# A change to a kernel

A Trainium2 kernel in Tile. Each change is traced through the code before it is run; then its result is given, and at the end why.

## The inputs

From the reference program:

~~~python
D_MODEL = 1024
BATCH = 1
SEQ = 256
DEPTH = 1
HEAD_DIM = 64
FOX_HEADS = 6
DIL_CONFIGS = ((128, 1), (512, 4), (2048, 16))
DIL_HEADS_PER_GROUP = 2
DIL_GROUPS = len(DIL_CONFIGS)
DIL_HEADS = DIL_HEADS_PER_GROUP * DIL_GROUPS
MEM_HEADS = 4
MEM_LEN = 256
FOX_W = FOX_HEADS * HEAD_DIM
DIL_W = DIL_HEADS * HEAD_DIM
MEM_W = MEM_HEADS * HEAD_DIM
N_BRANCHES = 3
QBLK = 128
DBLK = 128
T5_BUCKETS = 32
T5_MAX_EXACT = T5_BUCKETS // 2
T5_MAX_DISTANCE = 2048
N_EXPERTS = 32
TOP_K = 4
D_FF_EXPERT = D_MODEL
SWIGLU_LIMIT = 7.0
SWIGLU_ALPHA = 1.702
EBLK = 128
LN_EPS = 1e-5
DEEPNORM_ALPHA = (2 * DEPTH) ** 0.25
DEEPNORM_BETA = (8 * DEPTH) ** -0.25
OFF_FOX_QKV = 0
OFF_FOX_F = OFF_FOX_QKV + 3 * FOX_W
OFF_DIL_QKV = OFF_FOX_F + FOX_HEADS
OFF_MEM_Q = OFF_DIL_QKV + 3 * DIL_W
OFF_GATES = OFF_MEM_Q + MEM_W
D_IN = OFF_GATES + N_BRANCHES * D_MODEL
kernel_name = 'hybrid_fox_dilated_mem_moe_block'
~~~

The reference program's inputs, by name, type and shape:

~~~text
x: float32 [1, 256, 1024]
mem: float32 [1, 256, 1024]
w_in: float32 [1, 1024, 5638]
b_fgate: float32 [1, 6]
t5_bias: float32 [32, 6]
w_mem_kv: float32 [1, 1024, 512]
w_br_fox: float32 [1, 384, 1024]
w_br_dil: float32 [1, 384, 1024]
w_br_mem: float32 [1, 256, 1024]
w_out: float32 [1, 1024, 1024]
ln1_g: float32 [1, 1024]
ln1_b: float32 [1, 1024]
w_router: float32 [1, 1024, 32]
b_router: float32 [1, 32]
w_exp_in: float32 [1, 32, 1024, 2048]
b_exp_in: float32 [1, 32, 2048]
w_exp_out: float32 [1, 32, 1024, 1024]
b_exp_out: float32 [1, 32, 1024]
ln2_g: float32 [1, 1024]
ln2_b: float32 [1, 1024]
~~~

## The kernel

This version passes the check below. Parts that the changes do not touch are left out, as marked.

~~~python
import math
from contextlib import ExitStack
import numpy as np
import concourse.bass as bass
import concourse.tile as tile
from concourse import mybir
from concourse.bass import ds
from concourse._compat import with_exitstack
F32 = mybir.dt.float32
F32R = mybir.dt.float32r
BF16 = mybir.dt.bfloat16
I32 = mybir.dt.int32
AF = mybir.ActivationFunctionType
ALU = mybir.AluOpType
AX = mybir.AxisListType
PSUM = bass.MemoryType.PSUM
DRAM = bass.MemoryType.DRAM
P = 128
T = 256
D = 1024
KD = D // P
HD = 64
NE = 32
TOPK = 4
C = 64
FF = 1024
NEG = -1e30
ALPHA = 2.0 ** 0.25
EPS = 1e-5
LIMIT = 7.0
SWA = 1.702
SHIFT = 1000.0
DILS = (1, 4, 16)
GB = 2
LASTK = 2
CI, CIO, CSEL, CSUM, CUS, CI2 = 0, 128, 256, 288, 320, 448
CNU, CM, COH, CEND = 448, 704, 960, 1344
# ... lines 38 to 59 left out
def group_rows():
    g = np.zeros((3, 6), np.float32)
    for h in range(6):
        g[h // 2, h] = 1.0
    return g
@with_exitstack
def block_kernel(ctx: ExitStack, tc: tile.TileContext, x, xT, memT, w_in, b_fgate, t5, w_mem_kv, w_br, w_out,
                 ln, ln1c, w_router, b_router, w1, b1, w2, b2, cst, grp, out):
    nc = tc.nc
    kp = lambda ap: ap.rearrange("(k p) f -> p k f", p=P)
    more_, extra_ = [], []
    const = ctx.enter_context(tc.tile_pool(name="const", bufs=1))
    slots = ctx.enter_context(tc.tile_pool(name="slots", bufs=1))
    dram = ctx.enter_context(tc.tile_pool(name="dram", bufs=1, space=DRAM))
    def slot(i, k, f):
        pool = {"m": more_, "e": extra_}.get(i[0], slots)
        pool = pool[0] if isinstance(pool, list) else pool
        t = pool.tile([P, {"h": 2048, "e": 2048, "w": 1024}.get(i[0], 4096)], F32, tag=i, name="slot_" + i)
        return t[:, 0:k * f].rearrange("p (k f) -> p k f", k=k)
    c2 = const.tile([P, CI2], F32, name="c2")
    ident, IOTA, SEL = c2[:, CI:CIO], c2[:, CIO:CSEL], c2[:, CSEL:CSUM]
    lnc = const.tile([P, 2, KD], F32, name="lnc")
    zn_hi = const.tile([P, 2, D], F32R, name="zn_hi")
    zn_lo = const.tile([P, 2, D], F32R, name="zn_lo")
    gate = const.tile([P, 2, NE], F32, name="gate")
    posx = const.tile([P, 2, NE], F32, name="posx")
    gov = const.tile([P, 2, NE], F32, name="gov")
    over = const.tile([P, 1], I32, name="over")
    sel_bf = const.tile([P, NE], BF16, name="sel_bf")
    b1s = const.tile([P, 2 * FF], BF16, name="b1s")
    b2s = const.tile([P, D], BF16, name="b2s")
    lns = const.tile([P, D], BF16, name="lns")
    s = const.tile([P, 2, GB, C], F32R, name="s")
    def places(b):
        for tt in range(2):
            i = nc.vector.tensor_tensor(
                s[:, tt], IOTA[:, None, 0:C].to_broadcast([P, GB, C]),
                posx[:, tt, b * GB:(b + 1) * GB, None].to_broadcast([P, GB, C]), op=ALU.is_equal)
        return i.ins
    pacc_s = ctx.enter_context(ExitStack())
    with ExitStack() as s1:
        s5 = s1.enter_context(ExitStack())
        pp = s5.enter_context(tc.tile_pool(name="pp", bufs=3, space=PSUM))
        s2 = s1.enter_context(ExitStack())
        pa = s2.enter_context(tc.tile_pool(name="pa", bufs=1, space=PSUM))
        at = s2.enter_context(tc.tile_pool(name="at", bufs=2))
        cs = at.tile([P, CEND - CI2], F32, name="cs", bufs=1)
        CONST = lambda a, b: cs[:, a - CI2:b - CI2]
        NU, MASK = CONST(CNU, CM), CONST(CM, COH)
        tab = at.tile([35, 6], F32, name="tab", bufs=1)
        bf_b = at.tile([P, 6], F32, name="bf_b", bufs=1)
        n_raw, n_w = [0], [0]
        def split(src, hi, lo):
            w = slot(f"w{n_raw[0] % 4}", *src.shape[1:])
            n_raw[0] += 1
            nc.sync.dma_start(w, src)
            nc.scalar.copy(hi, w)
            nc.vector.tensor_sub(lo, w, hi.bitcast(F32))
        def halves(i):
            v = slot(i, 2 * KD, T).rearrange("p (s k) f -> p s k f", s=2)
            return v, lambda u, k: v[:, u, k].bitcast(F32R)
        def load_x(v, src, k0, k1):
            split(src[:, k0:k1], v[:, 0, k0:k1].bitcast(F32R), v[:, 1, k0:k1].bitcast(F32R))
        def weights(src, ring, step=2, before=None):
            pieces = []
            k, f = src.shape[1:]
            for i in range(0, k, step):
                if before:
                    before(i, i + step)
                v = slot(f"h{ring[n_w[0] % len(ring)]}", 2 * step, f).rearrange("p (s k) f -> p s k f", s=2).bitcast(F32R)
                n_w[0] += 1
                split(src[:, i:i + step], v[:, 0], v[:, 1])
                pieces.append(v)
            return lambda u, k: pieces[k // step][:, u, k % step]
        EARLY, LATE = (4, 5, 6, 7, 0, 1, 2, 3), (4, 5, 6, 7)
        def product(ps, a, b, ca, cb, ks, first=True, last=True):
            for j, k in enumerate(ks):
                for i, (u, v) in enumerate(((0, 0), (0, 1), (1, 0))):
                    nc.tensor.matmul(ps, a(u, k)[:, ca], b(v, k)[:, cb], start=first and i + j == 0,
                                     stop=last and i == 2 and j == len(ks) - 1)
        def cols(i, n=P):
            return slice(i * n, (i + 1) * n)
        def tokens(xt, w, c0, n, tt, name):
            ps = pp.tile([P, 512], F32, tag="pp", name=name)
            product(ps[:, :n], xt, w, cols(tt), slice(c0, c0 + n), range(KD))
            return ps
        def qk(xt, w, c0, n, scale, name, rev=False):
            t = at.tile([P, 3, T], F32, tag="qk", name=name, bufs=4)
            for b in range(n):
                ps = pp.tile([P, 512], F32, tag="pp", name=name)
                product(ps[:, :T], w, xt, slice(c0 + b * P, c0 + (b + 1) * P), slice(0, T), range(KD))
                if rev:
                    nc.vector.tensor_scalar_mul(t[:, b, ::-1], ps[:, :T], 0.125)
                elif scale:
                    nc.scalar.mul(t[:, b, :], ps[:, :T], 0.125)
                else:
                    nc.vector.tensor_copy(t[:, b, :], ps[:, :T])
            return t
# ... lines 158 to 169 left out
        v_m = at.tile([P, 2, 384], F32, tag="v", name="v_m", bufs=3)
        for tt in range(2):
# ... lines 172 to 176 left out
        pt = pa.tile([P, 512], F32, tag="po", name="po_t")
        nc.tensor.matmul(pt[0:6, :384], tab, CONST(COH, CEND)[0:35], start=True, stop=True)
        tw = at.tile([P, 2, 384], F32, tag="s", name="tw", bufs=3)[0:6, 0]
        nc.vector.tensor_copy(tw, pt[0:6, :384])
        td = dram.tile([6, 384], F32, name="td")
        nc.scalar.dma_start(td, tw)
        toep = at.tile([P, 6, T], F32, name="toep", bufs=1)
        nc.scalar.dma_start(toep, bass.AP(tensor=td.tensor, offset=td.offset, ap=[[1, P], [384, 6], [1, T]]))
        CAUSAL, TURNED, ALL = ((0, 0), (1, 0), (1, 1)), ((0, 0), (0, 1), (1, 0)), ((0, 0), (0, 1), (1, 0), (1, 1))
        def rows(blocks):
            n = [sum(q == i for q, _ in blocks) * P for i in range(2)]
            return (0, n[0]), (n[0], n[0] + n[1])
        def scores(qt_, kt_, pr, blocks, name):
            sc = pa.tile([P, 2, 512], F32, tag="sc", name=name)
            for j in range(2):
                r = slice(j * HD, (j + 1) * HD)
                for q, (a, b) in enumerate(rows(blocks)):
                    nc.tensor.matmul(sc[:, j, a:b], qt_[r, pr, q * P:(q + 1) * P], kt_[r, pr, 0:b - a], start=True, stop=True)
            return sc
        def exps(sc, blocks, bias, name, s=None):
            st = at.tile([P, 3, 4], F32, tag="st", name="st_" + name, bufs=5)
            p = at.tile([P, 2, 512], F32, tag="p", name="p_" + name, bufs=4)
# ... lines 199 to 203 left out
            else:
                if s is None:
                    s = at.tile([P, 2, 384], F32, tag="s", name="s_" + name, bufs=3)
# ... lines 207 to 218 left out
        def weighted(p, blocks, sc4, v, vc, pr, name):
# ... lines 220 to 223 left out
            pT = at.tile([P, 2, 512], F32, tag="pT", name="pT_" + name, bufs=2)
            for j in range(2):
                for q, (a, b) in enumerate(rows(blocks)):
                    nc.vector.tensor_scalar_mul(p[:, j, a:b], p[:, j, a:b], sc4[:, 2 * j + q:2 * j + q + 1])
                pt = pa.tile([P, 512], F32, tag="pt", name="pt_" + name, bufs=2)
# ... lines 229 to 234 left out
            po = pa.tile([P, 512], F32, tag="po", name="po_" + name)
# ... lines 236 to 240 left out
            if blocks is TURNED:
                o = at.tile([P, T], F32, tag="o", name="o_" + name)
# ... lines 243 to 248 left out
        for pr in range(2):
            p, st = exps(scores(q_m, k_m, pr, ALL, "sc_m"), ALL, None, "m")
            rd = at.tile([P, 4], F32, tag="rd", name="rd", bufs=1)
# ... lines 252 to 254 left out
        v_f = at.tile([P, 2, 384], F32, tag="v", name="v_f", bufs=3)
        z = at.tile([P, 4, 2, 6], F32, tag="z", name="z", bufs=1)
        for tt in range(2):
# ... lines 258 to 264 left out
        logf = at.tile([P, 2, 4, NE], F32, tag="logf", name="logf", bufs=1)
        nc.gpsimd.memset(logf, 0.0)
        for tt in range(2):
# ... lines 268 to 272 left out
        po = pa.tile([P, 512], F32, tag="po", name="po_c")
        lf = [logf[:, tt].rearrange("p a b -> p (a b)") for tt in range(2)]
        nc.tensor.matmul(po[:, 0:T], lf[0], NU, start=True, stop=False)
        nc.tensor.matmul(po[:, P:T], lf[1], NU[:, 0:P], start=False, stop=True)
        ckf = at.tile([P, T], F32, tag="o", name="ckf")
        nc.vector.tensor_copy(ckf, po[:, 0:T])
        ckp = at.tile([P, T], BF16, name="ckp", bufs=1)
        pt = pa.tile([P, 512], F32, tag="pt", name="pt_c", bufs=2)
        for q in range(2):
            nc.tensor.transpose(pt[:, 32 * q:32 * (q + 1)], ckf[0:32, q * P:(q + 1) * P], ident[0:32, 0:32])
        cq = at.tile([P, 64], F32, tag="cq", name="cq", bufs=1)
        nc.vector.tensor_copy(cq, pt[:, 0:64])
        parts(nc.vector, ckf, ckp)
        for pr in range(3):
            dec = at.tile([P, 2, 384], F32, tag="s", name="dec", bufs=3)
            ck = pa.tile([P, 2, T], F32, tag="pt", name="pt_d", bufs=2)
# ... lines 289 to 291 left out
            for j in range(2):
                h = 2 * pr + j
                for q, (a, b) in enumerate(rows(CAUSAL)):
                    nc.vector.scalar_tensor_tensor(dec[:, j, a:b], ck[:, j, 0:b - a], cq[:, 32 * q + h:32 * q + h + 1],
                                                   MASK[:, 2 * P - b + a:2 * P], op0=ALU.subtract, op1=ALU.add)
            p, st = exps(scores(q_f, k_f, pr, CAUSAL, "sc_f"), CAUSAL, lambda j, q, a, b: dec[:, j, a:b], "f", dec)
            rd = at.tile([P, 4], F32, tag="rd", name="rd", bufs=1)
            nc.vector.reciprocal(rd, st[:, 2])
            weighted(p, CAUSAL, rd, v_f, pr * P, pr, "f")
        q_d = qk(xTs, weights(w_in["dq"], EARLY), 0, 3, True, "q_d", rev=True)
        k_d = qk(xTs, weights(w_in["dk"], EARLY), 0, 3, False, "k_d")
        wv = weights(w_in["dv"], EARLY)
        v_d = at.tile([P, 2, 384], F32, tag="v", name="v_d", bufs=3)
        dil = []
        lse = at.tile([P, 6, 12], F32, tag="lse", name="lse", bufs=1)
        for g in range(3):
            p, st = exps(scores(q_d, k_d, g, TURNED, "sc_d"), TURNED,
                         lambda j, q, a, b: toep[:, 2 * g + j, q * P:q * P + b - a], "d")
            dil.append((p, st))
            if g < 2:
                ps = tokens(xTs, wv, 0, 384, g, "ps_v")
                nc.scalar.copy(v_d[:, g, :], ps[:, :384])
            else:
                wg = weights(w_in["g0"], LATE)
                gate0 = slot("h3", 4, T)
                for m in range(4):
                    ps = pp.tile([P, 512], F32, tag="pp", name="ps_g")
                    product(ps[:, :T], wg, xTs, cols(m), slice(0, T), range(KD))
                    nc.scalar.activation(gate0[:, m], ps[:, :T], AF.Sigmoid)
            nc.vector.tensor_copy(lse[:, 0, 4 * g:4 * g + 4], st[:, 2])
            nc.vector.tensor_copy(lse[:, 1, 4 * g:4 * g + 4], st[:, 0])
        nc.scalar.activation(lse[:, 2], lse[:, 0], AF.Ln)
        nc.vector.tensor_add(lse[:, 1], lse[:, 1], lse[:, 2])
        mg = at.tile([P, 3, 4], F32, tag="mg", name="mg", bufs=1)
# ... lines 326 to 331 left out
        nc.vector.tensor_add(mg[:, 1], mg[:, 1], lse[:, 3, 8:12])
        nc.vector.reciprocal(mg[:, 2], mg[:, 1])
        nc.vector.reciprocal(lse[:, 4], lse[:, 0])
        nc.vector.tensor_mul(lse[:, 4], lse[:, 4], lse[:, 3])
        for g in range(3):
# ... lines 337 to 340 left out
        TILES = {"reuse_waits": "tile"}
        s5.close()
        more_.append(ctx.enter_context(tc.tile_pool(name="more", bufs=1, **TILES)))
        p3 = s1.enter_context(tc.tile_pool(name="p3", bufs=2, side="right", **TILES))
        s3 = s1.enter_context(ExitStack())
        s4 = s1.enter_context(ExitStack())
        pg = s4.enter_context(tc.tile_pool(name="pg", bufs=1, **TILES))
        pz = s3.enter_context(tc.tile_pool(name="pz", bufs=8, space=PSUM, **TILES))
        def bank(name):
            return pz.tile([P, 512], F32, tag="z", name=name)
        xs = p3.tile([P, 2, D], F32, name="xs", bufs=1)
        nc.gpsimd.dma_start(xs, x.rearrange("(t p) d -> p t d", p=P))
        br_b = p3.tile([P, NE], F32, name="br_b", bufs=1)
        nc.gpsimd.dma_start(br_b, b_router.partition_broadcast(P))
        wrb = p3.tile([P, 2, KD, NE], F32, name="wrb", bufs=1)
        nc.gpsimd.dma_start(wrb[:, 0], kp(w_router))
        us_bf = p3.tile([P, 2, P], BF16, name="us_bf", bufs=1)
        nc.gpsimd.memset(us_bf[:, 1, :], 1.0)
        nc.gpsimd.tensor_copy(us_bf[:, 0, :], c2[:, CUS:CI2])
        for i in (1, 0):
            nc.gpsimd.tensor_mul(wrb[:, i], wrb[:, 0], lnc[:, i, :, None].to_broadcast([P, KD, NE]))
        ones = p3.tile([P, P], F32, name="ones", bufs=1)
        nc.gpsimd.memset(ones, 1.0)
        wsum = p3.tile([P, 2, 4, NE], F32, name="wsum", bufs=1)
        nc.gpsimd.tensor_add(wsum, wrb[:, :, 0:4], wrb[:, :, 4:8])
        nc.gpsimd.tensor_add(wsum[:, :, 0:2], wsum[:, :, 0:2], wsum[:, :, 2:4])
        nc.gpsimd.tensor_add(wsum[:, :, 0], wsum[:, :, 0], wsum[:, :, 1])
        rows_ = p3.tile([P, 2, NE], F32, name="rows_", bufs=1)
        bst = p3.tile([P, FF], F32, tag="bst", name="bst", bufs=1)
        nc.gpsimd.memset(bst, 0.0)
        for src, dst, n in ((ln, lns, D), (b1, b1s, 2 * FF), (b2, b2s, D)):
            for c0 in range(0, n, FF):
                cc = slice(c0, c0 + FF)
                for i in (0, 2, 3):
                    nc.gpsimd.dma_start(bst[32 * i:32 * i + src.shape[0]], src[:, cc])
                parts(nc.gpsimd, bst, dst[:, cc])
        mg_t = []
        mgT = lambda u, k: mg_t[k // 4][:, u, k % 4].bitcast(F32R)
        for c in range(2):
            gates = [gate0] if c == 0 else []
            for b in range(len(gates), 3):
                wg = weights(w_in[f"g{2 * b + c}"], LATE)
# ... lines 383 to 386 left out
                g = pg.tile([P, 4, T], F32, tag=f"gt{b}", name=f"gt{b}", bufs=1) if b else slot("h3", 4, T)
# ... lines 388 to 390 left out
            mg_t.append(pg.tile([P, 2, 4, T], F32, tag=f"mg{c}", name=f"mg{c}", bufs=1))
            wb = weights(kp(w_br)[:, :, cols(c, 512)], LATE)
            for b, ks in enumerate(((0, 1, 2), (3, 4, 5), (6, 7))):
                ps = [bank("ps_b") for m in range(4)]
# ... lines 395 to 402 left out
            for m in range(0, 4, 2):
                nc.scalar.copy(mg_t[c][:, 0, m:m + 2].bitcast(F32R), gates[0][:, m:m + 2])
                nc.vector.tensor_sub(mg_t[c][:, 1, m:m + 2].bitcast(F32R), gates[0][:, m:m + 2], mg_t[c][:, 0, m:m + 2])
        s3.close()
        py = s3.enter_context(tc.tile_pool(name="py", bufs=1, space=PSUM, side="right", **TILES))
        y = [[py.tile([P, 512], F32, tag=f"y{tt}{c}", name=f"y{tt}{c}") for c in range(2)] for tt in range(2)]
        pz = s3.enter_context(tc.tile_pool(name="pr", bufs=2, space=PSUM, **TILES))
        def bank2(name):
            return pz.tile([P, 512], F32, tag="q", name=name)
        ps = bank2("ps_w")
        nc.tensor.matmul(ps[:, 0:2 * NE].rearrange("p (a b) -> p a b", a=2), ones, wsum[:, :, 0], start=True, stop=True)
        nc.vector.tensor_copy(rows_, ps[:, 0:2 * NE].rearrange("p (a b) -> p a b", a=2))
        nc.vector.tensor_add(rows_[:, 1], rows_[:, 1], br_b)
        wo = weights(kp(w_out), LATE, step=1)
        for k in range(KD - LASTK):
            for tt in range(2):
                for c in range(2):
                    product(y[tt][c], mgT, wo, cols(tt), cols(c, 512), (k,), k == 0, False)
        zero = p3.tile([P, NE], F32, name="zero", bufs=1)
        nc.gpsimd.memset(zero, 0.0)
        st = p3.tile([P, 2, 2, 6], F32, name="st", bufs=1)
        zT = [p3.tile([P, KD, P], F32, tag="zT", name="zT") for tt in range(2)]
        def turn_back(tt, c):
            ps = bank("ps_z")
            for i in range(4):
                nc.tensor.transpose(ps[:, cols(i)], xs[:, tt, cols(4 * c + i)], ident)
            nc.scalar.copy(zT[tt][:, 4 * c:4 * c + 4], ps.rearrange("p (a b) -> p a b", a=4))
        nc.scalar.activation(zT[0][:, 0, 0:1], mg_t[1][:, 0, 3, T - 1:T], AF.Sqrt, scale=0.0)
        todo = []
        for tt in range(2):
            for c in range(2):
                product(y[tt][c], mgT, wo, cols(tt), cols(c, 512), range(KD - LASTK, KD), False, True)
                zt = xs[:, tt, cols(c, 512)]
                nc.vector.scalar_tensor_tensor(zt, zt, ALPHA, y[tt][c], op0=ALU.mult, op1=ALU.add)
                nc.vector.bn_stats(st[:, tt, c], zt)
                todo.append((tt, c))
                if len(todo) > 2:
                    turn_back(*todo.pop(0))
        s4.close()
        extra_.append(ctx.enter_context(tc.tile_pool(name="extra", bufs=1, **TILES)))
        mask = p3.tile([P, 2, NE], BF16, name="mask", bufs=1)
        lgs = []
        turn_back(*todo.pop(0))
        for tt in range(2):
            pr = bank2("ps_r")
            for k in range(KD):
                if tt == 0 and k == 4:
                    turn_back(*todo.pop(0))
                nc.tensor.matmul(pr[32 * (k % 4):32 * (k % 4) + 32, 0:P], wrb[:, 0, k, :], zT[tt][:, k], start=k < 4, stop=k >= 4)
            mv = moments(nc, p3, st[:, tt])
            nc.vector.tensor_scalar(mv[:, 2:3], mv[:, 0:1], mv[:, 3:4], -1.0, op0=ALU.mult, op1=ALU.mult)
            lu = p3.tile([P, NE], F32, tag="lu", name="lu")
            nc.vector.scalar_tensor_tensor(lu, rows_[:, 0], mv[:, 2:3], rows_[:, 1], op0=ALU.mult, op1=ALU.add)
            rp = p3.tile([P, P], F32, tag="rp", name="rp")
            nc.vector.tensor_copy(rp, pr[:, 0:P])
            pl = bank2("ps_l")
            nc.tensor.matmul(pl[:, 0:NE], rp, c2[:, CSUM:CUS], start=True, stop=True)
            lg = p3.tile([P, NE], F32, tag="lg", name="lg")
            nc.vector.scalar_tensor_tensor(lg, pl[:, 0:NE], mv[:, 3:4], lu, op0=ALU.mult, op1=ALU.add)
            m8 = p3.tile([P, 8], F32, tag="m8", name="m8")
            nc.vector.max(m8, lg)
            lgs.append((lg, m8))
            gt = p3.tile([P, 3, NE], F32, tag="gt", name="gt")
            sm = p3.tile([P, 1], F32, tag="sm", name="sm")
            nc.vector.tensor_scalar(gt[:, 0], lg, m8[:, 3:4], None, op0=ALU.is_gt, op1=ALU.add, accum_out=sm)
            nc.vector.tensor_scalar(gt[:, 1], lg, m8[:, 3:4], None, op0=ALU.is_equal)
            nc.vector.tensor_tensor_scan(gt[:, 2], gt[:, 1], zero, sm, op0=ALU.add, op1=ALU.add)
            nc.vector.scalar_tensor_tensor(gt[:, 2], gt[:, 2], float(TOPK), gt[:, 1], op0=ALU.is_le, op1=ALU.mult)
            nc.vector.tensor_add(mask[:, tt, :], gt[:, 0], gt[:, 2])
            zn = xs[:, tt, :]
            nc.scalar.activation(zn_hi[:, tt, :], zn, AF.Identity, scale=mv[:, 3:4], bias=mv[:, 2:3])
            nc.vector.tensor_scalar(zn, zn, mv[:, 0:1], mv[:, 3:4], op0=ALU.subtract, op1=ALU.mult)
            for eng, cc in ((nc.gpsimd, slice(0, 512)), (nc.gpsimd if tt == 0 else nc.vector, slice(512, D))):
                eng.tensor_sub(zn_lo[:, tt, cc], zn[:, cc], zn_hi[:, tt, cc].bitcast(F32))
        ps = bank2("ps_p")
        nc.tensor.matmul(ps[:, 0:NE], us_bf[:, 0, :], mask[:, 0, :], start=True, stop=True)
# ... lines 479 to 482 left out
        pos = ps[:, 0:2 * NE].rearrange("p (a b) -> p a b", a=2)
        nc.vector.scalar_tensor_tensor(posx, mask, -SHIFT, pos, op0=ALU.mult, op1=ALU.add)
        ins = places(0)
        with tc.issue_after(ins):
            for tt in range(2):
                lg, m8 = lgs[tt]
                ex = p3.tile([P, NE], F32, tag="ex", name="ex")
                sm = p3.tile([P, 4], F32, tag="smx", name="smx")
                nc.vector.tensor_scalar_mul(sm[:, 0:1], m8[:, 0:1], -1.0)
                nc.scalar.activation(ex, lg, AF.Exp, bias=sm[:, 0:1])
                nc.vector.scalar_tensor_tensor(ex, ex, 1.0, mask[:, tt, :], op0=ALU.mult, op1=ALU.mult, accum_out=sm[:, 1:2])
                nc.vector.reciprocal(sm[:, 2:3], sm[:, 1:2])
                nc.vector.tensor_scalar_mul(gate[:, tt, :], ex, sm[:, 2:3])
            nc.vector.scalar_tensor_tensor(gov, pos, float(C), gate, op0=ALU.is_ge, op1=ALU.mult)
            most = p3.tile([P, 1], F32, name="most", bufs=1)
            nc.vector.tensor_reduce(most, ps[:, 2 * NE:3 * NE], axis=AX.X, op=ALU.max)
            nc.vector.tensor_copy(over, most)
        s3.close()
        pacc = pacc_s.enter_context(tc.tile_pool(name="pacc", bufs=1, space=PSUM, side="right", **TILES))
        acc = [pacc.tile([P, 2, 512], F32, tag=f"acc{tt}", name=f"acc{tt}") for tt in range(2)]
    with ExitStack() as s1:
        p2 = s1.enter_context(tc.tile_pool(name="p2", bufs=2, side="right", **TILES))
        pw = s1.enter_context(tc.tile_pool(name="pw", bufs=1, space=PSUM, **TILES))
        xe = {}
        def gather(b):
            if b:
                places(b)
            t = p2.tile([P, KD, GB * C], F32, tag="xe", name="xe")
            for k in range(0, KD, 2):
                ps = pw.tile([P, 512], F32, tag="t", name="ps_x")
                mm = None
                for i in range(2):
                    with ExitStack() as after:
                        if mm is not None:
                            after.enter_context(tc.issue_after(mm.ins))
                        for n in range(4):
                            tt, zz = n // 2, (zn_hi, zn_lo)[n % 2]
                            mm = nc.tensor.matmul(ps[:, i * GB * C:(i + 1) * GB * C], zz[:, tt, (k + i) * P:(k + i + 1) * P],
                                                  s[:, tt].rearrange("p a b -> p (a b)"), start=n == 0, stop=n == 3)
                for i in range(2):
                    nc.vector.tensor_scalar(t[:, k + i, :], ps[:, i * GB * C:(i + 1) * GB * C], lnc[:, 0, k + i:k + i + 1],
                                            lnc[:, 1, k + i:k + i + 1], op0=ALU.mult, op1=ALU.add)
            xe[b] = t
        seq = [(w1, 0, u) for u in range(8)]
        for e in range(NE):
            seq += [(w1, e + 1, u) for u in range(8)] if e + 1 < NE else []
            seq += [(w2, e, u) for u in range(4)]
        turn = (("h0",), ("h1",), ("h2",), ("m",), ("x",), ("o",), ("h3",), ("e2",), ("e0",), ("w0", "w1"), ("w2", "w3"), ("h4",), ("h5",),
                ("h6",), ("h7",), ("e1",))
        ready, n_s, n_u = [], 0, 0
        def part_of(w, e, u, h):
            if w is w1:
                return kp(w1[e])[:, u, h * FF:(h + 1) * FF]
            if e < NE - 1:
                return kp(w2[e])[:, 2 * u + h]
            k = 4 * (u % 2) + 2 * h
            return kp(w2[e])[:, k:k + 2, u // 2 * 512:(u // 2 + 1) * 512]
        def unit():
            nonlocal n_s, n_u
            if not ready:
                i = turn[n_s % len(turn)]
                n_s += 1
                w, e, u = seq[n_u]
                n = 2 if i[0] in ("m", "x", "o") and n_u + 1 < len(seq) else 1
                if len(i) == 2:
                    halves = [slot(j, 1, 1024)[:, 0] for j in i]
                else:
                    t = slot(i[0], 2 * n, 1024)
                    halves = [t[:, j] for j in range(2 * n)]
                if seq[n_u + n - 1][:2] != (w, e) or len(i) == 2 or (w is w2 and e == NE - 1):
                    for j, h in enumerate(halves):
                        src = part_of(*seq[n_u + j // 2], j % 2)
                        nc.sync.dma_start(h.rearrange("p (k f) -> p k f", k=2) if len(src.shape) == 3 else h, src)
                elif w is w1:
                    nc.sync.dma_start(t.rearrange("p (k a) f -> p k (a f)", a=2), kp(w1[e])[:, u:u + n])
                else:
                    nc.sync.dma_start(t, kp(w2[e])[:, 2 * u:2 * u + 2 * n])
                n_u += n
                ready.extend((halves[2 * j], halves[2 * j + 1]) for j in range(n))
            return ready.pop(0)
        def inner(e):
            xt = xe[e // GB]
            s0 = (e % GB) * C
            hp = [pw.tile([P, 512], F32, tag=f"h{i}", name=f"h{i}") for i in range(2)]
            for i in range(2):
                for g in range(2):
                    f0 = i * FF + g * 512
                    nc.tensor.matmul(hp[i][g * C:(g + 1) * C, :], sel_bf[:, e:e + 1].to_broadcast([P, C]),
                                     b1s[:, f0:f0 + 512], start=True, stop=False)
            for k in range(KD):
                wt = unit()
                for i in range(2):
                    for g in range(2):
                        nc.tensor.matmul(hp[i][g * C:(g + 1) * C, :], xt[:, k, s0:s0 + C], wt[i][:, g * 512:(g + 1) * 512],
                                         start=False, stop=k == KD - 1)
            return swiglu(nc, p2, hp[0], hp[1])
        def turned(e, act):
            sg = p2.tile([P, 2, P], F32, tag="sg", name="sg", bufs=1)
            for tt in range(2):
                nc.vector.tensor_scalar(sg[:, tt], IOTA, posx[:, tt, e:e + 1], gate[:, tt, e:e + 1], op0=ALU.is_equal,
                                        op1=ALU.mult)
            ps = pw.tile([P, 512], F32, tag="t", name="ps_s")
            for tt in range(2):
                nc.tensor.transpose(ps[:, tt * P:(tt + 1) * P], sg[:, tt], ident)
            sgT = p2.tile([P, T], F32, tag="sgT", name="sgT")
            nc.scalar.copy(sgT, ps[:, :T])
            ps = pw.tile([P, 512], F32, tag="t", name="ps_a")
            for i in range(4):
                nc.tensor.transpose(ps[:, i * P:(i + 1) * P], act[:, i * P:(i + 1) * P], ident)
            actT = p2.tile([P, 4, P], F32, tag="actT", name="actT")
            nc.scalar.copy(actT, ps.rearrange("p (a b) -> p a b", a=4))
            return sgT, lambda k: actT[:, k % 4, k // 4 * C:(k // 4 + 1) * C]
        def outer(e, act):
            sgT, actT = turned(e, act)
            yp = pw.tile([P, 512], F32, tag="y", name="yp")
            for g in range(2):
                nc.tensor.matmul(yp[g * C:(g + 1) * C, :], sel_bf[:, e:e + 1].to_broadcast([P, C]),
                                 b2s[:, g * 512:(g + 1) * 512], start=True, stop=False)
            for k in range(KD):
                if k % 2 == 0:
                    wt = unit()
                for g in range(2):
                    nc.tensor.matmul(yp[g * C:(g + 1) * C, :], actT(k), wt[k % 2][:, g * 512:(g + 1) * 512], start=False,
                                     stop=k == KD - 1)
            ys = p2.tile([P, 512], F32, tag="ys", name="ys")
            nc.vector.tensor_copy(ys, yp)
            for tt in range(2):
                for g in range(2):
                    r = slice(g * C, (g + 1) * C)
                    nc.tensor.matmul(acc[tt][:, g, :], sgT[r, tt * P:(tt + 1) * P], ys[r, :], start=e == 0, stop=False)
        def outer_last(e, act, done):
            sgT, actT = turned(e, act)
            for g in range(2):
                yp = pw.tile([P, 512], F32, tag=("y", "h0")[g], name="yp")
                nc.tensor.matmul(yp[0:C, :], sel_bf[:, e:e + 1].to_broadcast([P, C]), b2s[:, g * 512:(g + 1) * 512], start=True,
                                 stop=False)
                for k in range(KD):
                    if k % 4 == 0:
                        wt = unit()
                    i = k % 2
                    nc.tensor.matmul(yp[i * C:(i + 1) * C, :], actT(k), wt[k // 2 % 2][:, i * 512:(i + 1) * 512], start=k == 1,
                                     stop=k >= KD - 2)
                ys = p2.tile([P, 512], F32, tag="ys", name="ys")
                nc.scalar.copy(ys, yp)
                for tt in range(2):
                    nc.tensor.matmul(acc[tt][:, g, :], sgT[:, tt * P:(tt + 1) * P], ys, start=False, stop=True)
                    done(tt, g)
        def spread(r, dst):
            for i in range(2):
                for g in range(2):
                    ps = pw.tile([P, 512], F32, tag="t", name="ps_l")
                    nc.tensor.matmul(ps, sel_bf[:, r + i:r + i + 1].to_broadcast([P, P]), lns[:, g * 512:(g + 1) * 512],
                                     start=True, stop=True)
                    nc.scalar.copy(dst[:, i, g * 512:(g + 1) * 512], ps)
        def residual_rows():
            rx = slot("x", 4, D)
            h, l1 = rx[:, 0:2], rx[:, 2:4]
            spread(0, l1)
            for tt in range(2):
                nc.gpsimd.tensor_add(h[:, tt], zn_hi[:, tt, :].bitcast(F32), zn_lo[:, tt, :].bitcast(F32))
                nc.gpsimd.tensor_mul(h[:, tt], h[:, tt], l1[:, 0])
                nc.gpsimd.tensor_add(h[:, tt], h[:, tt], l1[:, 1])
            return h
        def residual(h):
            al = p2.tile([P, P], F32, name="al", bufs=1)
            nc.gpsimd.tensor_scalar_mul(al, ident, ALPHA)
            for tt in range(2):
                for g in range(2):
                    nc.tensor.matmul(acc[tt][:, g, :], al, h[:, tt, g * 512:(g + 1) * 512], start=False, stop=False)
        gather(0)
        acts = {0: inner(0)}
        for e in range(NE):
            if e % GB == 0 and e + GB < NE:
                gather(e // GB + 1)
            if e == NE - 2:
                h = residual_rows()
            if e + 1 < NE:
                acts[e + 1] = inner(e + 1)
            if e == NE - 2:
                residual(h)
            if e < NE - 1:
                outer(e, acts.pop(e))
        l2, z2 = slot("e0", 2, D), slot("e1", 2, D)
        spread(2, l2)
        outp = out.rearrange("(t p) d -> p t d", p=P)
        def statistics(pool):
            return pool.tile([P, 2, 2, 6], F32, tag="st", name="st", bufs=1)
        def last_norm(pool, z, st):
            ts, os = slot("h6", 4, 512), slot("h7", 4, 512)
            for tt in range(2):
                mv = moments(nc, pool, st[:, tt])
                if tt == 0:
                    nc.vector.tensor_scalar(mv[:, 2:3], mv[:, 0:1], mv[:, 3:4], -1.0, op0=ALU.mult, op1=ALU.mult)
                for c in (1, 0):
                    cc = slice(c * 512, (c + 1) * 512)
                    t, o = ts[:, 2 * tt + c], os[:, 2 * tt + c]
                    if tt == 0 and c:
                        nc.scalar.activation(t, z[tt][:, c], AF.Identity, scale=mv[:, 3:4], bias=mv[:, 2:3])
                        nc.gpsimd.tensor_mul(t, t, l2[:, 0, cc])
                        nc.gpsimd.tensor_add(o, t, l2[:, 1, cc])
                        nc.gpsimd.dma_start(outp[:, tt, cc], o)
                    else:
                        nc.vector.scalar_tensor_tensor(t, z[tt][:, c], mv[:, 0:1], l2[:, 0, cc], op0=ALU.subtract, op1=ALU.mult)
                        nc.vector.scalar_tensor_tensor(o, t, mv[:, 3:4], l2[:, 1, cc], op0=ALU.mult, op1=ALU.add)
                        nc.sync.dma_start(outp[:, tt, cc], o)
        st = statistics(p2)
        outer_last(NE - 1, acts.pop(NE - 1), lambda tt, c: nc.vector.bn_stats(st[:, tt, c], acc[tt][:, c]))
        last_norm(p2, acc, st)
        for tt in range(2):
            nc.scalar.copy(z2[:, tt, :], acc[tt].rearrange("p a b -> p (a b)"))
    pacc_s.close()
    n_most = nc.values_load(over[0:1, 0:1], min_val=0, max_val=T)
    with tc.If(n_most > C):
        with ExitStack() as s1:
            po = s1.enter_context(tc.tile_pool(name="po", bufs=1))
            pw = s1.enter_context(tc.tile_pool(name="pwo", bufs=1, space=PSUM))
            one1 = po.tile([1, P], F32, name="one1")
            nc.vector.memset(one1, 1.0)
            hT = slot("h5", KD, T)
            for tt in range(2):
                zz = slot("w0", 1, D)[:, 0]
                nc.vector.tensor_add(zz, zn_hi[:, tt, :].bitcast(F32), zn_lo[:, tt, :].bitcast(F32))
                for k in range(KD):
                    ps = pw.tile([P, 512], F32, tag="t", name="ps_o")
                    nc.tensor.transpose(ps[:, :P], zz[:, k * P:(k + 1) * P], ident)
                    nc.vector.tensor_scalar(hT[:, k, tt * P:(tt + 1) * P], ps[:, :P], lnc[:, 0, k:k + 1],
                                            lnc[:, 1, k:k + 1], op0=ALU.mult, op1=ALU.add)
            with tc.For_i(0, NE, 1) as e:
                wt1 = [slot(i, 1, 2 * FF) for i in ("h0", "h1", "h2", "h3")] + [slot("x", 2, 2 * FF), slot("o", 2, 2 * FF)]
                wt1 = [w[:, j] for w in wt1 for j in range(w.shape[1])]
                for k in range(KD):
                    nc.sync.dma_start(wt1[k], w1[ds(e, 1)].rearrange("a (k p) f -> p (a k) f", p=P)[:, k])
                bt = slot("e2", 1, 2 * FF)[0:1, 0]
                nc.sync.dma_start(bt, b1[ds(e, 1), :])
                bt2 = slot("w1", 1, D)[0:1, 0]
                nc.sync.dma_start(bt2, b2[ds(e, 1), :])
                ge = po.tile([P, 2, 1], F32, name="ge")
                nc.vector.tensor_copy(ge, gov[:, :, ds(e, 1)])
                for tt in range(2):
                    hp = [pw.tile([P, 2, 512], F32, tag=f"h{i}", name=f"ho{i}") for i in range(2)]
                    for i in range(2):
                        for g in range(2):
                            f0 = i * FF + g * 512
                            nc.tensor.matmul(hp[i][:, g, :], one1, bt[:, f0:f0 + 512], start=True, stop=False)
                            for k in range(KD):
                                nc.tensor.matmul(hp[i][:, g, :], hT[:, k, tt * P:(tt + 1) * P], wt1[k][:, f0:f0 + 512],
                                                 start=False, stop=k == KD - 1)
                    act = swiglu(nc, po, hp[0].rearrange("p a b -> p (a b)"), hp[1].rearrange("p a b -> p (a b)"))
                    aT = po.tile([P, KD, P], F32, tag="aT", name="aT")
                    for g in range(2):
                        ps = pw.tile([P, 512], F32, tag="t", name="ps_o")
                        for i in range(4):
                            nc.tensor.transpose(ps[:, i * P:(i + 1) * P], act[:, (4 * g + i) * P:(4 * g + i + 1) * P], ident)
                        nc.scalar.copy(aT[:, 4 * g:4 * g + 4, :], ps.rearrange("p (a b) -> p a b", a=4))
                    for g in range(2):
                        wt2 = slot("m", KD, 512)
                        nc.sync.dma_start(wt2, w2[ds(e, 1)].rearrange("a (k p) f -> p (a k) f", p=P)[:, :, g * 512:(g + 1) * 512])
                        yp = pw.tile([P, 512], F32, tag="y", name="yo")
                        nc.tensor.matmul(yp, one1, bt2[:, g * 512:(g + 1) * 512], start=True, stop=False)
                        for k in range(KD):
                            nc.tensor.matmul(yp, aT[:, k, :], wt2[:, k, :], start=False, stop=k == KD - 1)
                        nc.vector.scalar_tensor_tensor(z2[:, tt, g * 512:(g + 1) * 512], yp, ge[:, tt, 0:1],
                                                       z2[:, tt, g * 512:(g + 1) * 512], op0=ALU.mult, op1=ALU.add)
            z = [z2[:, tt].rearrange("p (a b) -> p a b", a=2) for tt in range(2)]
            st = statistics(po)
            for tt in range(2):
                for c in range(2):
                    nc.vector.bn_stats(st[:, tt, c], z[tt][:, c])
            last_norm(po, z, st)
def parts(eng, x, dst):
    eng.tensor_copy(dst, x)
    eng.tensor_sub(x[64:128], x[64:128], dst[64:128])
    eng.tensor_copy(dst[64:128], x[64:128])
    eng.tensor_sub(x[96:128], x[96:128], dst[96:128])
    eng.tensor_copy(dst[96:128], x[96:128])
def moments(nc, pool, st):
    mv = pool.tile([P, 4], F32, tag="mv", name="mv")
    nc.vector.bn_aggr(mv[:, 0:2], st.rearrange("p a b -> p (a b)"))
    nc.vector.tensor_scalar_add(mv[:, 2:3], mv[:, 1:2], EPS)
    nc.scalar.sqrt(mv[:, 2:3], mv[:, 2:3])
    nc.vector.reciprocal(mv[:, 3:4], mv[:, 2:3])
    return mv
def swiglu(nc, pool, hg, hl):
    n = hg.shape[-1]
    a = pool.tile([P, n], F32, tag="sw_a", name="sw_a", bufs=1)
    nc.vector.tensor_scalar_min(a, hg, LIMIT)
    s = pool.tile([P, n], F32, tag="sw_s", name="sw_s", bufs=1)
    nc.scalar.activation(s, a, AF.Sigmoid, scale=SWA)
    act = pool.tile([P, n], F32, tag="sw_l", name="sw_l")
    nc.vector.tensor_scalar(act, hl, LIMIT, -LIMIT, op0=ALU.min, op1=ALU.max)
    nc.vector.scalar_tensor_tensor(act, act, 1.0, a, op0=ALU.add, op1=ALU.mult)
    nc.vector.tensor_mul(act, act, s)
    return act
SPLITS = (("fq", 0, 384), ("fk", 384, 768), ("fv", 768, 1158), ("dq", 1158, 1542), ("dk", 1542, 1926), ("dv", 1926, 2310),
          ("mq", 2310, 2566)) + tuple((f"g{i}", 2566 + 512 * i, 3078 + 512 * i) for i in range(6))
def kernel(**inputs):
# ... lines 779 to 783 left out
    arrays = {
# ... lines 785 to 790 left out
        "w_router": lay(a["w_router"][0]), "b_router": lay(a["b_router"][0]),
        "w1": lay(a["w_exp_in"][0]), "b1": lay(a["b_exp_in"][0]), "w2": lay(a["w_exp_out"][0]), "b2": lay(a["b_exp_out"][0]),
        "cst": shape_constants(), "grp": group_rows(),
    }
# ... lines 795 to 797 left out
    t = {n: nc.dram_tensor("in_" + n, v.shape, mybir.dt.from_np(v.dtype), kind="ExternalInput").ap()
         for n, v in arrays.items()}
    out = nc.dram_tensor("out_0", (T, D), F32, kind="ExternalOutput").ap()
    with tile.TileContext(nc) as tc:
        block_kernel(tc, t["x"], t["xT"], t["memT"], {n: t["w_in_" + n] for n, _, _ in SPLITS}, t["b_fgate"], t["t5"],
                     t["w_mem_kv"], t["w_br"], t["w_out"], t["ln"], t["ln1c"],
                     t["w_router"], t["b_router"], t["w1"], t["b1"], t["w2"], t["b2"], t["cst"], t["grp"], out)
    r = run_bass_kernel_spmd(nc, [{"in_" + n: v for n, v in arrays.items()}], core_ids=[0])
    return r.results[0]["out_0"].reshape(1, T, D)
~~~

## The check

Each version is built for the chip and then run in the instruction-level simulator with its race detector on. The run must end, and the outputs must be finite and agree with the reference within bounds. A version can fail by a data race, a semaphore race, a deadlock, NaN or inf, wrong values, a read of memory that it has not written, or a refusal by the build. The simulator fills memory that was never written with NaN and refuses most reads of bytes that still belong to an earlier tile. Tile gives a tile its slot at its first write; tiles of one tag take their slots in the order in which the code first writes them, while other ready work may be reordered; a deadlock over slots is found when the kernel is built. The race detector takes semaphore waits and drains, with what follows from them, as order. Queue order serves between TensorE's matmuls and transposes, except in the row-tile case below; on another engine it does not order a compute instruction's write after an earlier compute instruction's read, whatever the distance. It also counts as data races, when nothing orders them, two engines on one PSUM bank and 32-partition quadrant, reads included; two matmuls from different row tiles of one tiling mode into one bank and quadrant; and two Pool instructions in which different Q7 cores both read or both write the same 16 partitions, the cores being counted from each operand's start partition. A wait on an engine's compute instruction covers its earlier compute instructions. Most reads of SBUF or PSUM bytes last written under another tensor's name are refused, padding included.

## Change 1, to the kernel above

~~~diff
--- before.py
+++ after.py
@@ -553,6 +553,12 @@
                     for j, h in enumerate(halves):
                         src = part_of(*seq[n_u + j // 2], j % 2)
                         nc.sync.dma_start(h.rearrange("p (k f) -> p k f", k=2) if len(src.shape) == 3 else h, src)
+                elif n_u > len(seq) - 2 * len(turn):
+                    for j in range(n):
+                        w, e, u = seq[n_u + j]
+                        nc.sync.dma_start(t[:, 2 * j:2 * j + 2],
+                                          kp(w1[e])[:, u].rearrange("p (a f) -> p a f", a=2) if w is w1 else
+                                          kp(w2[e])[:, 2 * u:2 * u + 2])
                 elif w is w1:
                     nc.sync.dma_start(t.rearrange("p (k a) f -> p k (a f)", a=2), kp(w1[e])[:, u:u + n])
                 else:
@@ -610,8 +616,9 @@
                 for g in range(2):
                     r = slice(g * C, (g + 1) * C)
                     nc.tensor.matmul(acc[tt][:, g, :], sgT[r, tt * P:(tt + 1) * P], ys[r, :], start=e == 0, stop=False)
-        def outer_last(e, act, done):
+        def outer_last(e, act, half):
             sgT, actT = turned(e, act)
+            nc.scalar.activation(z2[:, 0, 0:1], sgT[:, 0:1], AF.Sqrt, scale=0.0)
             for g in range(2):
                 yp = pw.tile([P, 512], F32, tag=("y", "h0")[g], name="yp")
                 nc.tensor.matmul(yp[0:C, :], sel_bf[:, e:e + 1].to_broadcast([P, C]), b2s[:, g * 512:(g + 1) * 512], start=True,
@@ -626,11 +633,12 @@
                 nc.scalar.copy(ys, yp)
                 for tt in range(2):
                     nc.tensor.matmul(acc[tt][:, g, :], sgT[:, tt * P:(tt + 1) * P], ys, start=False, stop=True)
-                    done(tt, g)
+                    if g == 0:
+                        half(tt)
         def spread(r, dst):
             for i in range(2):
                 for g in range(2):
-                    ps = pw.tile([P, 512], F32, tag="t", name="ps_l")
+                    ps = pw.tile([P, 512], F32, tag="ty"[g], name="ps_l")
                     nc.tensor.matmul(ps, sel_bf[:, r + i:r + i + 1].to_broadcast([P, P]), lns[:, g * 512:(g + 1) * 512],
                                      start=True, stop=True)
                     nc.scalar.copy(dst[:, i, g * 512:(g + 1) * 512], ps)
@@ -642,7 +650,7 @@
                 nc.gpsimd.tensor_add(h[:, tt], zn_hi[:, tt, :].bitcast(F32), zn_lo[:, tt, :].bitcast(F32))
                 nc.gpsimd.tensor_mul(h[:, tt], h[:, tt], l1[:, 0])
                 nc.gpsimd.tensor_add(h[:, tt], h[:, tt], l1[:, 1])
-            return h
+            return rx
         def residual(h):
             al = p2.tile([P, P], F32, name="al", bufs=1)
             nc.gpsimd.tensor_scalar_mul(al, ident, ALPHA)
@@ -655,41 +663,49 @@
             if e % GB == 0 and e + GB < NE:
                 gather(e // GB + 1)
             if e == NE - 2:
-                h = residual_rows()
+                rx = residual_rows()
             if e + 1 < NE:
                 acts[e + 1] = inner(e + 1)
             if e == NE - 2:
-                residual(h)
+                residual(rx)
+                l2 = rx[:, 2:4]
+                spread(2, l2)
             if e < NE - 1:
                 outer(e, acts.pop(e))
-        l2, z2 = slot("e0", 2, D), slot("e1", 2, D)
-        spread(2, l2)
+        z2 = slot("e1", 2, D)
         outp = out.rearrange("(t p) d -> p t d", p=P)
         def statistics(pool):
             return pool.tile([P, 2, 2, 6], F32, tag="st", name="st", bufs=1)
-        def last_norm(pool, z, st):
+        def last_norm(pool, z, st, last):
             ts, os = slot("h6", 4, 512), slot("h7", 4, 512)
-            for tt in range(2):
-                mv = moments(nc, pool, st[:, tt])
+            mv = [pool.tile([P, 4], F32, tag="mv", name="mv") for tt in range(2)]
+            for tt in range(2):
+                last(tt)
+                nc.vector.bn_aggr(mv[tt][:, 0:2], st[:, tt].rearrange("p a b -> p (a b)"))
+                nc.vector.tensor_scalar_add(mv[tt][:, 2:3], mv[tt][:, 1:2], EPS)
+                nc.scalar.sqrt(mv[tt][:, 2:3], mv[tt][:, 2:3])
+            for tt in range(2):
+                nc.vector.reciprocal(mv[tt][:, 3:4], mv[tt][:, 2:3])
                 if tt == 0:
-                    nc.vector.tensor_scalar(mv[:, 2:3], mv[:, 0:1], mv[:, 3:4], -1.0, op0=ALU.mult, op1=ALU.mult)
+                    nc.vector.tensor_scalar(mv[tt][:, 2:3], mv[tt][:, 0:1], mv[tt][:, 3:4], -1.0, op0=ALU.mult, op1=ALU.mult)
                 for c in (1, 0):
                     cc = slice(c * 512, (c + 1) * 512)
                     t, o = ts[:, 2 * tt + c], os[:, 2 * tt + c]
                     if tt == 0 and c:
-                        nc.scalar.activation(t, z[tt][:, c], AF.Identity, scale=mv[:, 3:4], bias=mv[:, 2:3])
+                        nc.scalar.activation(t, z[tt][:, c], AF.Identity, scale=mv[tt][:, 3:4], bias=mv[tt][:, 2:3])
                         nc.gpsimd.tensor_mul(t, t, l2[:, 0, cc])
                         nc.gpsimd.tensor_add(o, t, l2[:, 1, cc])
-                        nc.gpsimd.dma_start(outp[:, tt, cc], o)
                     else:
-                        nc.vector.scalar_tensor_tensor(t, z[tt][:, c], mv[:, 0:1], l2[:, 0, cc], op0=ALU.subtract, op1=ALU.mult)
-                        nc.vector.scalar_tensor_tensor(o, t, mv[:, 3:4], l2[:, 1, cc], op0=ALU.mult, op1=ALU.add)
-                        nc.sync.dma_start(outp[:, tt, cc], o)
+                        nc.vector.scalar_tensor_tensor(t, z[tt][:, c], mv[tt][:, 0:1], l2[:, 0, cc], op0=ALU.subtract,
+                                                       op1=ALU.mult)
+                        nc.vector.scalar_tensor_tensor(o, t, mv[tt][:, 3:4], l2[:, 1, cc], op0=ALU.mult, op1=ALU.add)
+                    nc.sync.dma_start(outp[:, tt, cc], o)
         st = statistics(p2)
-        outer_last(NE - 1, acts.pop(NE - 1), lambda tt, c: nc.vector.bn_stats(st[:, tt, c], acc[tt][:, c]))
-        last_norm(p2, acc, st)
-        for tt in range(2):
-            nc.scalar.copy(z2[:, tt, :], acc[tt].rearrange("p a b -> p (a b)"))
+        with tc.manual_schedule(engines={mybir.EngineType.DVE, mybir.EngineType.Activation}):
+            outer_last(NE - 1, acts.pop(NE - 1), lambda tt: nc.vector.bn_stats(st[:, tt, 0], acc[tt][:, 0]))
+            last_norm(p2, acc, st, lambda tt: nc.vector.bn_stats(st[:, tt, 1], acc[tt][:, 1]))
+            for tt in range(2):
+                nc.scalar.copy(z2[:, tt, :], acc[tt].rearrange("p a b -> p (a b)"))
     pacc_s.close()
     n_most = nc.values_load(over[0:1, 0:1], min_val=0, max_val=T)
     with tc.If(n_most > C):
@@ -708,8 +724,8 @@
                     nc.vector.tensor_scalar(hT[:, k, tt * P:(tt + 1) * P], ps[:, :P], lnc[:, 0, k:k + 1],
                                             lnc[:, 1, k:k + 1], op0=ALU.mult, op1=ALU.add)
             with tc.For_i(0, NE, 1) as e:
-                wt1 = [slot(i, 1, 2 * FF) for i in ("h0", "h1", "h2", "h3")] + [slot("x", 2, 2 * FF), slot("o", 2, 2 * FF)]
-                wt1 = [w[:, j] for w in wt1 for j in range(w.shape[1])]
+                wt1 = [slot(i, 1, 2 * FF)[:, 0] for i in ("h0", "h1", "h2", "h3", "h4", "e0")]
+                wt1 += [slot("o", 2, 2 * FF)[:, j] for j in range(2)]
                 for k in range(KD):
                     nc.sync.dma_start(wt1[k], w1[ds(e, 1)].rearrange("a (k p) f -> p (a k) f", p=P)[:, k])
                 bt = slot("e2", 1, 2 * FF)[0:1, 0]
@@ -745,10 +761,10 @@
                                                        z2[:, tt, g * 512:(g + 1) * 512], op0=ALU.mult, op1=ALU.add)
             z = [z2[:, tt].rearrange("p (a b) -> p a b", a=2) for tt in range(2)]
             st = statistics(po)
-            for tt in range(2):
+            def stats(tt):
                 for c in range(2):
                     nc.vector.bn_stats(st[:, tt, c], z[tt][:, c])
-            last_norm(po, z, st)
+            last_norm(po, z, st, stats)
 def parts(eng, x, dst):
     eng.tensor_copy(dst, x)
     eng.tensor_sub(x[64:128], x[64:128], dst[64:128])
~~~

### Trace

1. Hunks in order.
- H1, `unit()`: a new branch for `n_u > len(seq) - 2 * len(turn)` issues one DMA per unit into `t[:, 2j:2j+2]`.
- H2, `outer_last`: adds a ScalarE `Sqrt` from `sgT[:, 0:1]` into `z2[:, 0, 0:1]` (tag `e1`); `half(tt)` runs only for `g == 0`.
- H3, `spread`: PSUM tag `t` for g=0, `y` for g=1, pool `pw`.
- H4, `residual_rows` returns `rx` (tag `x`, [P,4,D]).
- H5, main loop: `l2 = rx[:, 2:4]`, filled at e=30; `last_norm` takes `last`, two `mv` tiles, all stores on `nc.sync`; `manual_schedule` on DVE and ACT.
- H6, overflow loop: `wt1` from `h0..h4`, `e0` and two calls of `slot("o", ...)`.
- H7, `stats` passed to `last_norm`.

2. H1 data. `len(seq)` = 8 + 31·12 + 4 = 384, `len(turn)` = 16, so the branch starts at n_u = 353. It is reached only when all n units share `(w, e)` and `t` exists. For `w1`, `kp(w1[e])[:, u]` is [P,2048], rearranged to [P,2,1024], matching `t[:, 2j:2j+2]`. For `w2`, `[:, 2u:2u+2]` is [P,2,1024]. Both keep a contiguous last dimension and give the bytes the old branch gave. The rebinding of `w, e, u` is local, and the `ready.extend` generator has its own `j`.

3. Which tag holds which unit? A cycle of 16 turns covers 13 + 3·2 = 19 units; 20 cycles end at 380. Cycle 19 starts at 361: h0 361, h1 362, h2 363, m 364-365, x 366-367, o 368-369, h3 370, e2 371, e0 372, w0/w1 373, w2/w3 374, h4 375, h5 376, h6 377, h7 378, e1 379; then h0 380, h1 381, h2 382, m 383 (n=1). Block e starts at 8+12e: 356-363 are `w1[30]`, 364-367 `w2[29]`, 368-375 `w1[31]`, 376-379 `w2[30]`, 380-383 `w2[31]`. So the last unit tile of `x` is read in `outer(29)`, before `rx` is made at e=30, and no unit takes `x` afterwards. `rx` can live to the end as `l2`.

4. H4/H5, `rx`. `residual(rx)` reads `rx[:, tt, ...]` for tt 0, 1, the same bytes as the old `h`. `spread(2, l2)` overwrites `rx[:, 2:4]` on ScalarE after GpSimd read `l1[:, 0]`, `l1[:, 1]` there. Both are accesses to one tile, traced reads first, so Tile places the write-after-read wait. All four (i, g) pieces are written, under the name `slot_x`, before `last_norm` reads `l2`. Rows `r + i` = 2, 3 are unchanged.

5. H3, does tag `y` deadlock or grow PSUM? The shape [P,512] equals `yp`'s one bank, so `pw` stays at t, h0, h1, y. Trace order on `y` (bufs=1): `yp` of `outer(29)`, two `ps_l` in `spread(0)`, two in `spread(2)`, `yp` of `outer(30)`, `yp` of `outer_last` g=0. Each tile is written and fully read before the next is traced, and no reader needs a later tile. The new matmuls have `start=True` and cover all 128 partitions, as do the two opening bias matmuls of `yp` in `outer` together; written-bits left by one do not reach the other. In `outer_last` quadrants 0-1 start at the bias matmul and 2-3 at `k == 1`.

6. H2, `z2`. The name is bound by `z2 = slot("e1", 2, D)` before `outer_last` is called. Its first write moves earlier. The previous `e1` tile is unit 379, (`w2`, 30, 3), read by matmuls of `outer(30)`, which need `sgT` and `actT` copies of `turned(30)`, all traced before the `Sqrt`. No cycle forms. `sgT` was just written in full by `nc.scalar.copy(sgT, ps[:, :T])`, and `scale=0.0` on finite values gives sqrt(0) = 0. The byte is overwritten by `nc.scalar.copy(z2[:, 0, :], ...)` on the same tile, a tracked write after write.

7. H5, statistics. `half(0)`, `half(1)` write `st[:, tt, 0]` after the g=0 matmul with `stop=True` into `acc[tt][:, 0]`; `last(tt)` writes `st[:, tt, 1]` directly ahead of `bn_aggr(st[:, tt])`. All four entries are written before use. `acc[tt]` spans two banks, g=0 and g=1 apart, so `half(tt)` and the g=1 matmul touch different banks.

8. Two live `mv` tiles. `p2` has `bufs=2`, enough for both. In the `If` block the call is `last_norm(po, z, st, stats)` and `po = tc.tile_pool(name="po", bufs=1)`; `pool.tile([P, 4], F32, tag="mv", name="mv")` passes no `bufs`, so one slot serves both. Trace order on DVE: `bn_aggr(mv[0])`, add, (ACT sqrt), `stats(1)`, `bn_aggr(mv[1])`, then `reciprocal(mv[0])` and the readers of `mv[0]`. `mv[1]` needs the slot until `mv[0]` is released. Do the remaining readers of `mv[0]` depend on `mv[1]`? They read `mv[0]`, `z[0]`, `l2`, and write `ts[:, 0:2]`, `os[:, 0:2]`; none touches `mv[1]`. This call is outside `manual_schedule`, so the ready tt=0 work may go ahead of the `mv[1]` write. The first writes keep code order, mv[0] then mv[1]. No cycle arises here.

9. Manual section, fixed DVE and ACT order. `ts`, `os` take h6, h7, last held by units 377, 378. `yp` on `h0` waits for `swiglu` of expert 31, traced earlier. PSUM reads of `acc[0]`: ACT reads bank c=1 after DVE's `bn_stats` there (ordered through `mv`); DVE reads c=0; the closing ACT copy reads both banks. The Trainium skill, "PSUM — Partial Sum Buffer", states that read against read by two engines collides; Tile serializes same-bank pairs of one tile. How `manual_schedule` treats this is not in the printed lines, and the Trainium skill does not say.

10. H6, `wt1`. `[slot("o", 2, 2 * FF)[:, j] for j in range(2)]` evaluates `slot` once per j, so two tiles A and B of tag `o` are made; the old line made one tile and sliced it. `slots` has `bufs=1`. Writes: `dma_start(wt1[6])` gives A the slot, `dma_start(wt1[7])` needs it for B and waits for A's release. A's readers are the k=6 matmuls for every (tt, i, g), eight in all. For (tt 0, i 0, g 0) the k=7 matmul reads B. Could TensorE issue all eight k=6 matmuls before any k=7? Within tt=0 the other (i, g) groups could be brought to k=6. For tt=1, `hp` takes new tiles of tags `h0`, `h1` in `pwo` with `bufs=1`; these wait for the tt=0 tiles, released by `swiglu`, which reads the sums after k=7. The chain is: B's DMA waits on A's release, which waits on k=6 of tt=1, which waits on the `hp` slot, which waits on `swiglu` of tt=0, which waits on k=7 of tt=0, which waits on B's DMA. No reordering breaks it. The `If` body is scheduled at build whatever `n_most` turns out to be.

11. Rest of H6/H7. `h4` and `e0` are [P,2048] with shape matching `wt1[k]`; `e0` no longer holds `l2`, and `x` is not reused in the loop. Stores from `nc.sync` go to four disjoint regions of `outp`.

12. Weighing. Step 10 gives a slot cycle on tag `o` that holds on every schedule and shows at build, ahead of any simulation. The `mv` slot of step 8 is resolved by reordering, and the open point of step 9 could only appear later. The forecast is a deadlock over slots reported by the build.

Verdict before the run: it deadlocks (chance of passing: 4 in 100).

### Result

The version deadlocked.

~~~text
DeadlockException: Deadlock detected!
Tile slot_o_7129 (needed by I-7137, InstDMACopy from kernel.py::730) is waiting for a slot of tag 'o' of pool 'slots' (bufs=1); all of that tag's slots are held by slot_o_7128.
If the tiles on a line above must be live at the same time, raise bufs= for their tag or give some of them another tag.
  line 817, in kernel: with tile.TileContext(nc) as tc:
~~~

## Trying a fix

Step 10 found it: `slot_o_7128` is tile A and `slot_o_7129` tile B, whose `dma_start` (I-7137, line 730) cannot get the one slot. One `slot("o", ...)` call must serve both slices. The paired `mv` tiles in `po` get two slots.

~~~diff
--- before.py
+++ after.py
@@ -679,5 +679,5 @@
         def last_norm(pool, z, st, last):
             ts, os = slot("h6", 4, 512), slot("h7", 4, 512)
-            mv = [pool.tile([P, 4], F32, tag="mv", name="mv") for tt in range(2)]
+            mv = [pool.tile([P, 4], F32, tag="mv", name="mv", bufs=2) for tt in range(2)]
             for tt in range(2):
                 last(tt)
@@ -726,5 +726,6 @@
             with tc.For_i(0, NE, 1) as e:
                 wt1 = [slot(i, 1, 2 * FF)[:, 0] for i in ("h0", "h1", "h2", "h3", "h4", "e0")]
-                wt1 += [slot("o", 2, 2 * FF)[:, j] for j in range(2)]
+                wt_o = slot("o", 2, 2 * FF)
+                wt1 += [wt_o[:, j] for j in range(2)]
                 for k in range(KD):
                     nc.sync.dma_start(wt1[k], w1[ds(e, 1)].rearrange("a (k p) f -> p (a k) f", p=P)[:, k])
~~~

One tile of 2 * 2048 columns fills tag `o` exactly, so `wt1[6]` and `wt1[7]` share its slot and the cycle is gone. The second `mv` slot adds a few bytes per partition to `po`; `p2` already has two. The remaining risk is a fault that the build's deadlock hid, chiefly in `manual_schedule`, where the fixed DVE and ACT order meets PSUM reads of `acc`. The counts found in the trace make that less likely than a pass. Chance of passing: 84 in 100.

The patched version passed the check.

The pass confirms that one `slot("o", ...)` call sliced twice cures the fault: the cycle is gone with no order added, and the change is kept whole. It gives up a few bytes of `po` for the second `mv` slot. It is not shown to be needed; step 8 found no cycle there. The patched version was not run on a chip.

## Why change 1 failed

Tiles of one tag that must be live together need as many slots, as the message's own advice on `bufs=` says. In `wt1 += [slot("o", 2, 2 * FF)[:, j] for j in range(2)]` the allocating call is evaluated once per `j`. Before the change, `slot("o", 2, 2 * FF)` was called once and its result sliced with `w[:, j]`, so both halves lived in one tile.

On a chip. The build stops while the instructions are being ordered, so no program exists and nothing reaches a chip.

The trace in hindsight. Step 10 decided it, and the run bore out its slot cycle.

Step 8 leaned on reordering to let two `mv` tiles share one slot of `po`. The patched version gives them two.

Step 9 left open how `manual_schedule` treats two engines on `acc`. The patched version keeps that block, and the check reported no race there. Whether the `If` body executed in that pass is not shown.

The trace named no second fault, and the pass showed none.

To carry over. When a change rewrites how a list of tile views is built, count how often the allocating call is evaluated: in the element expression of a comprehension it makes one tile per element. Compare that count with the tag's `bufs`; where it is larger, check whether any use of an earlier tile depends on a use of a later tile that must wait for its slot.
